# A change to a kernel

A Trainium2 kernel in raw Bass. Each change is traced through the code before it is run; then its result is given, and at the end why.

## The inputs

From the reference program:

~~~python
D_MODEL = 2048
BATCH = 1
SEQ = 256
DEPTH = 1
ATTN_WIDTH = D_MODEL // 2
HEAD_DIM_ATTN = 128
N_HEADS_ATTN = ATTN_WIDTH // HEAD_DIM_ATTN
DILATION_PATTERNS = ((128, 1), (512, 4), (2048, 16))
RET_WIDTH = D_MODEL // 2
N_HEADS_RET = 4
RET_V_DIM = RET_WIDTH // N_HEADS_RET
RET_QK_DIM = RET_V_DIM // 2
RET_CHUNK = 128
MIX_WIDTH = ATTN_WIDTH + RET_WIDTH
IN_SPLIT_SIZES = (ATTN_WIDTH, ATTN_WIDTH, ATTN_WIDTH, ATTN_WIDTH,
                  N_HEADS_RET * RET_QK_DIM, N_HEADS_RET * RET_QK_DIM, RET_WIDTH, RET_WIDTH)
IN_PROJ_WIDTH = sum(IN_SPLIT_SIZES)
IN_SPLIT_IDX = tuple(int(i) for i in np.cumsum(IN_SPLIT_SIZES)[:-1])
NORM_EPS = 1e-6
MASK_VALUE = -1e30
DEPTH_2 = 2
N_A = DEPTH_2 // 2
N_B = DEPTH_2 - N_A
A_QK_DIM = 128
A_V_DIM = 2 * A_QK_DIM
A_HEADS = D_MODEL // A_V_DIM
A_WIDTH = A_HEADS * A_V_DIM
B_HEAD_DIM = 128
B_HEADS = D_MODEL // B_HEAD_DIM
B_WIDTH = B_HEADS * B_HEAD_DIM
BLOCK = 128
NEG = -1e30
EPS = 1e-5
_drawn_inputs = setup_inputs
def setup_inputs(seed=0):
    out = dict(first_inputs(seed))
    for name, value in second_inputs(seed + 1).items():
        if name != "x":
            out[name + "_2"] = value
    return out
def setup_inputs(seed=0):
    import zlib
    import numpy as np
    out = dict(_drawn_inputs(seed))
    spreads = {}
    factors = {'norm_gain': 8.0,
     'b_ada': 3.62,
     'final_gain': 2.694,
     'b_mod_2': 5.839,
     'a_lam_k2_2': 8.0,
     'a_subln_g_2': 8.0,
     'kv_b_mod_2': 8.0}
    for name, (base, spread) in spreads.items():
        noise = np.random.default_rng([zlib.crc32(name.encode()), seed]).standard_normal(out[name].shape)
        drawn = base * np.exp(spread * noise) if base else spread * noise
        out[name] = __import__('jax').numpy.asarray(drawn.astype(out[name].dtype))
    for name, factor in factors.items():
        out[name] = (out[name] * factor).astype(out[name].dtype)
    return out
~~~

## The kernel

This version passes the check below. Parts that the changes do not touch are left out, as marked.

~~~python
import math
from contextlib import ExitStack
import numpy as np
import concourse.bass as bass
from concourse import mybir
F32 = mybir.dt.float32
F32R = mybir.dt.float32r
ALU = mybir.AluOpType
ACT = mybir.ActivationFunctionType
P = 128
D = 2048
SEQ = 256
TT = SEQ // P
KT = D // P
CHUNK = 512
STEP_KT = 2
STEPS = KT // STEP_KT
SLOTS = 8
LEAD = 4
GEMV_RING = 3
HEAD_RING = 5
TURN_BANKS = 4
TURNS = KT // 2
# ... lines 24 to 26 left out
FOX_HEADS = 16
HEAD = 128
WIDE = 256
QK_SCALE = HEAD ** -0.5
# ... lines 31 to 33 left out
NORM_EPS = 1e-6
EPS = 1e-5
LAM_INIT = 0.8 - 0.6 * math.exp(-0.3 * 0)
DN_ALPHA = (2.0 * 2) ** 0.25
(ADA_SHIFT, ADA_SCALE, ADA_GATE, A_SHIFT, A_SCALE, A_GATE, KV_SHIFT, KV_SCALE, B_SHIFT, B_SCALE,
# ... lines 39 to 45 stand in the diff
STEP_AT = {h: s for s, h in enumerate(STEP_HALVES)}
# ... lines 47 to 56 stand in the diff
SHORT = STEPS // 2
FIRST_PAIR = 2
HEAD_STEPS = 2 * HALF_KT
HEAD_TILES = 2 * KT
# ... lines 61 to 68 left out
VEC_FINAL = VEC_BIAS + MODS * KT
VEC_LN_G, VEC_LN_B = VEC_FINAL + KT, VEC_FINAL + 2 * KT
VECS = VEC_FINAL + 3 * KT
GATES = (ADA_GATE, A_GATE, B_GATE)
# ... lines 73 to 79 stand in the diff
        m, j = divmod(n - HEAD_STEPS, SHORT)
        return FIRST_ORDER[m], 0, m, j
# ... lines 82 to 112 left out
    for pair in range(PAIRS):
# ... lines 114 to 132 left out
def two_blocks(nc, a, out):
    UNITS = [DIL_HEADS + RET_HEADS, 2 * DIFF_HEADS, FOX_HEADS]
# ... lines 135 to 148 left out
        return 0 <= u < UNITS[layer] and not is_ret(layer, u) and (layer != 1 or u % 2 == 1)
    T = t_uses(UNITS, has_probs)
# ... lines 151 to 157 stand in the diff
        def sb(name, shape, dt=F32):
            return ctx.enter_context(nc.sbuf_tensor(name, shape, dt))
        def psum(name, shape):
            return ctx.enter_context(nc.psum_tensor(name, shape, F32))
        def sem(name):
            return ctx.enter_context(nc.semaphore(name))
# ... lines 164 to 169 stand in the diff
        with nc.sbuf_tensor("raw", [P, SLOTS, STEP_KT, CHUNK], F32) as raw:
            pass
        w_lo = sb("w_lo", [P, SLOTS, STEP_KT, CHUNK], F32R)
        gw = sb("gw", [P, GEMV_RING, D])
# ... lines 174 to 176 left out
        mod = sb("mod", [P, MODS, KT])
        scales = sb("scales", [P, 4, KT])
        kv_shift = sb("kv_shift", [P, KT])
        qk_t = sb("qk_t", [P, 2, 4 * P])
        probs = sb("probs", [P, 4 * 384])
        probs_t = sb("probs_t", [P, 2, 4 * P])
        bias = sb("bias", [P, 2, TT * SEQ])
        neg_max = sb("neg_max", [P, 4, TT])
        den = sb("den", [P, 4, TT])
        rden = sb("rden", [P, 4, TT])
        stats = sb("stats", [P, TT, 4, 6])
        moments = sb("moments", [P, TT, 2])
# ... lines 189 to 194 stand in the diff
        wf_hi = sb("wf_hi", [P, KT, FOX_HEADS], F32R)
        wf_lo = sb("wf_lo", [P, KT, FOX_HEADS], F32R)
        w_forget = probs[:, 512:512 + KT * FOX_HEADS].rearrange("p (k n) -> p k n", n=FOX_HEADS)
        ident = sb("ident", [P, P])
# ... lines 199 to 204 left out
        side = sb("side", [P, 2, CHUNK])
        banks = [psum(f"bank{i}", [P, CHUNK]) for i in range(8)]
        acc_banks, t_bank, s_banks, o_bank = banks[0:4], banks[4], banks[5:7], banks[7]
# ... lines 208 to 213 left out
        raw_landed = [sem(f"raw_landed{i}") for i in range(SLOTS)]
# ... lines 215 to 218 left out
        hi_ready = sem("hi_ready")
        lo_ready = sem("lo_ready")
        half_used = sem("half_used")
        parted = sem("parted")
        evacuated = sem("evacuated")
        gated = sem("gated")
        gate_stored = sem("gate_stored")
        gate_landed = sem("gate_landed")
        mod_ready = sem("mod_ready")
        tile_done = sem("tile_done")
# ... lines 229 to 236 left out
        summed = sem("summed")
        measured = sem("measured")
        gemv_used = sem("gemv_used")
        t_ready = sem("t_ready")
        t_free = sem("t_free")
        turned = sem("turned")
        turned_hi = sem("turned_hi")
        turned_lo = sem("turned_lo")
        shifted = sem("shifted")
# ... lines 246 to 257 left out
        scales_ready = sem("scales_ready")
# ... lines 259 to 266 left out
        normed = sem("normed")
        resid_ready = sem("resid_ready")
        var_ready = sem("var_ready")
        root_ready = sem("root_ready")
        squared = sem("squared")
# ... lines 272 to 277 stand in the diff
            eng.wait_ge(s, value)
        def decay_table(h):
            return area[:, K, h // 2, 1024 + (h % 2) * 512:1024 + (h % 2) * 512 + 512]
# ... lines 281 to 324 left out
        def turn_bank(m, r):
            return banks[4 + r % TURN_BANKS]
# ... lines 327 to 387 left out
        def _(pool):
# ... lines 389 to 406 left out
            def inverse_root(key):
                if key[0] == "head":
                    _, layer, u = key
                    n = HEAD_ROOTS[key]
                    pool.wait_ge(squared, TT * (n + 1))
                    nc.gpsimd.tensor_scalar(mean_sq[:], square_sums[:], 1.0 / WIDE, EPS if layer == 1 else NORM_EPS,
                                            ALU.mult, ALU.add).then_inc(meaned, 1)
                    pool.wait_ge(meaned, n + 1)
                elif key[0] == "x":
                    pool.wait_ge(consts_ready, 1)
                    pool.wait_ge(x_squared, TT)
# ... lines 418 to 431 stand in the diff
                for h in range(PAIR_STEPS):
                    for at, g in steps:
                        if h <= at < h + 1 and g + GEMV_RING < MODS * KT:
# ... lines 435 to 443 left out
            pool.wait_ge(raw_landed[1], 16)
# ... lines 445 to 453 left out
        def _(pe):
# ... lines 455 to 505 left out
            def turn_round(m, src, r):
                wait(pe, turned_lo, TURNS * (m - 1) + (r - TURN_BANKS + 1 if r >= TURN_BANKS else 0))
                bank = turn_bank(m, r)
                for k in range(2):
                    for tt in range(TT):
                        kt = 2 * r + k
                        last = nc.tensor.transpose(bank[:, k * SEQ + tt * P:k * SEQ + (tt + 1) * P],
                                                   src[:, tt, kt * P:(kt + 1) * P], ident[:])
                last.then_inc(turned, 1)
            def half(i, p0, c, j):
                if j == 0:
                    wait(pe, evacuated, i * 4 + (4 * p0 + 2 * c - 2))
                pe.wait_ge(lo_ready, i * 16 + (16 * p0 + STEPS * c + j + 1))
                products(c, j)
            def products(c, j):
                for k in range(STEP_KT):
# ... lines 522 to 537 stand in the diff
                    for j in range(STEPS - LEAD, STEPS):
                        if tt == 0:
                            pe.wait_ge(lo_ready, PAIR_STEPS * p + STEPS + j + 1)
                        for k in range(STEP_KT):
                            last = tile_products(1, j, k, tt)
                        if tt == TT - 1:
# ... lines 544 to 549 stand in the diff
                        for j in range(STEPS):
                            half(i, p0, c, j)
            def turn_and_pair(m, src, t_used):
                p = TURN_PAIR[m]
                pe.wait_ge(t_free, t_used)
                for r in range(TURN_BANKS):
                    turn_round(m, src, r)
                for c in range(2):
                    for j in range(STEPS):
                        if c == 0:
                            pe.wait_ge(turned_hi, TURNS * (m - 1) + j + 1)
                            pe.wait_ge(turned_lo, TURNS * (m - 1) + j + 1)
                        half(0, p, c, j)
                        if c == 0 and j < 2:
                            turn_round(m, src, TURN_BANKS + 2 * j)
                            turn_round(m, src, TURN_BANKS + 2 * j + 1)
# ... lines 566 to 677 left out
            for n in range(HEAD_STEPS, PAIR_STEPS * ATTENTION_PAIR[0]):
                short(n)
            attention_pair(4)
            attention_pair(5)
# ... lines 682 to 699 stand in the diff
            turn_and_pair(5, resid, T[("forget",)] + 1)
            attention_pair(24)
            attention_pair(25)
# ... lines 703 to 709 stand in the diff
            act.dma_start(ident[:], a["t_ident"]).then_inc(ident_landed, 16)
            def split_high(half, j, landed):
                b = j % LEAD
                act.wait_ge(raw_landed[j % SLOTS], landed)
                wait(act, half_used, half + (1 - LEAD))
                nc.scalar.copy(w_hi[:, b], raw[:, j % SLOTS]).then_inc(hi_ready, 1)
            def chunk_halves(i, scale, chunk, js):
                for j in js:
                    split_high(i * (STEPS * scale) + (STEPS * chunk + j), j,
                               i * (16 * scale) + 16 * (chunk + 1))
            def decay_powers(n):
                act.wait_ge(decay_ready, 1)
                act.wait_ge(head_lo, KT)
                wait(act, decay_used, n)
                nc.scalar.activation(side[:, 0], probs_t[:, 0], ACT.Exp, scale=decay[:, n:n + 1])
                nc.scalar.activation(side[:, 1], probs_t[:, 1], ACT.Exp,
                                     scale=decay[:, 4 + n:5 + n]).then_inc(decay_exped, 1)
            def keep(dst_of, scale):
                def copy_out(i, p0, c):
                    for tt in range(TT):
                        nc.scalar.activation(dst_of(i, p0, c, tt), acc_banks[2 * c + tt][:], ACT.Copy,
                                             scale=scale).then_inc(evacuated, 1)
                return copy_out
            def silu_gate(layer):
                def copy_out(i, p0, c):
                    for tt in range(TT):
# ... lines 736 to 741 stand in the diff
                    static = isinstance(i, int)
# ... lines 743 to 753 stand in the diff
                        log_sigmoid(1, TT * FOX_HEADS)
                    if copy_out and j == STEPS - 1:
                        act.wait_ge(half_used, i * 16 + (16 * p0 + h + 1))
                        copy_out(i, p0, c)
            def turn_plain(m):
                for r in range(TURNS):
                    act.wait_ge(turned, TURNS * (m - 1) + r + 1)
                    nc.scalar.copy(act_hi[:, 2 * r:2 * r + 2], banks[4 + r % TURN_BANKS][:].rearrange(
                        "p (k t) -> p k t", k=2)).then_inc(turned_hi, 1)
            def turn_scaled(m, n, shift):
                act.wait_ge(scales_ready, n)
                for r in range(TURNS):
                    turn_round(m, n, r, shift)
            def turn_round(m, n, r, shift):
                act.wait_ge(turned, TURNS * (m - 1) + r + 1)
                for k in range(2):
                    kt = 2 * r + k
                    last = nc.scalar.activation(act_hi[:, kt], turn_bank(m, r)[:, k * SEQ:(k + 1) * SEQ],
                                                ACT.Identity, scale=scales[:, n, kt:kt + 1],
                                                bias=shift[:, kt:kt + 1])
                last.then_inc(turned_hi, 1)
# ... lines 775 to 921 left out
            def keep_at(which, first, scale=1.0, col=0):
                return keep(lambda i, p0, c, tt: area[:, which, tt, bass.ds(
                    i * (2 * CHUNK) + (col + (2 * (p0 - first) + c) * CHUNK), CHUNK)], scale)
            def two_pairs(p0, copy_out):
                with act.Fori(0, 2) as i:
                    pair(i, p0, copy_out)
# ... lines 928 to 931 left out
            gate_rows_of(0)
            first_bias(1)
# ... lines 934 to 941 stand in the diff
            pair(0, 15, silu_gate(1))
            pair(0, 16, silu_gate(1))
            first_bias(2)
            turn_plain(3)
            gate_rows_of(1)
# ... lines 947 to 954 stand in the diff
            pair(0, 23, keep_at(Q, 23, QK_SCALE))
            pair(0, 24, keep_at(Q, 23, QK_SCALE))
# ... lines 957 to 964 left out
        def _(dve):
            chain = [0]
            def link(ins):
                chain[0] += 1
                ins.then_inc(dve_chain, 1)
                dve.wait_ge(dve_chain, chain[0])
            def chunk_halves(i, scale, chunk, js):
                for j in js:
# ... lines 973 to 978 stand in the diff
                nc.vector.tensor_tensor(w_lo[:, j % SLOTS], raw[:, j % SLOTS], w_hi[:, j % LEAD].bitcast(F32),
                                        ALU.subtract).then_inc(lo_ready, 1)
            def gemv_step(g):
# ... lines 982 to 985 left out
                nc.vector.tensor_tensor_reduce(out=w, in0=w, in1=c_act[:].rearrange("p (t n) -> p t n", t=TT),
                                               scale=1.0, scalar=0.0, op0=ALU.mult,
# ... lines 988 to 1080 left out
            def gate_y(layer):
                heads = ((4, 8, 10, 12), (2, 4, 6, 8), (4, 8, 12, 16))[layer]
                def take(i, p0, c):
                    p1 = p0 - GATE_PAIR[layer]
                    dve.wait_ge(finished, OUT0[layer] + heads[2 * p1 + c])
                    for tt in range(TT):
                        y = area[:, Q, tt, bass.ds(i * (2 * CHUNK) + (2 * p1 + c) * CHUNK, CHUNK)]
                        dve.wait_ge(evacuated, i * 4 + (4 * p0 + 2 * c + tt + 1))
                        nc.vector.tensor_tensor(y, y, side[:, tt], ALU.mult).then_inc(gated, 1)
                return take
            def add_out(layer):
                first = OUT_PAIR[layer]
                alpha = 1.0 if layer == 0 else DN_ALPHA
                def take(i, p0, c):
                    col = i * (2 * CHUNK) + (2 * (p0 - first) + c) * CHUNK
                    dve.wait_ge(half_used, i * 16 + (16 * p0 + STEPS * (c + 1)))
                    dve.wait_ge(gate_landed, 16 * (layer + 1))
                    for tt in range(TT):
                        nc.vector.tensor_tensor(side[:, tt], acc_banks[2 * c + tt][:], area[:, K, 0, bass.ds(col, CHUNK)],
                                                ALU.mult).then_inc(evacuated, 1)
                    for tt in range(TT):
                        x = resid[:, tt, bass.ds(col, CHUNK)]
# ... lines 1103 to 1108 stand in the diff
                                           resid[:, tt, bass.ds(col, CHUNK)]).then_inc(measured, 1)
                return take
            def last_out(i, p0, c):
                if c == 0:
                    add_out(2)(i, p0, c)
                    return
                gain, shift = row_places(2)
                half_row = [slice(n * D // 2, (n + 1) * D // 2) for n in range(2)]
# ... lines 1117 to 1123 stand in the diff
                                            ).then_inc(evacuated, 1)
                    dve.wait_ge(evacuated, 4 * p0 + 2 * c + tt + 1)
                    nc.vector.scalar_tensor_tensor(out=resid[:, tt, cols], in0=resid[:, tt, cols], scalar=DN_ALPHA,
# ... lines 1127 to 1133 stand in the diff
                    dve.wait_ge(rows_landed, 16 * 5)
                    for x in half_row:
# ... lines 1136 to 1142 stand in the diff
                                                       scalar=rstd[:, tt:tt + 1], in1=shift[:, x],
                                                       op0=ALU.mult, op1=ALU.add).then_inc(resid_ready, 1)
            def pair(p, take=None, last=False):
                gemv = gemv_steps(p)
                for h in range(PAIR_STEPS):
# ... lines 1148 to 1154 stand in the diff
                        if h <= at < h + 1:
                            gemv_step(g)
                            if g % KT == KT - 1:
                                finish_mod(g // KT)
                    if step:
                        values_step(*step)
                    if (p, h) == (FORGET_PAIR, FORGET_COPY):
                        dve.wait_ge(t_ready, T[("forget_rows",)] + 1)
                        for n, used in enumerate((forget_copied, t_free)):
                            cols = slice(n * P, (n + 1) * P)
# ... lines 1165 to 1168 left out
                    if (p, h) in NORM_ROW_AT:
                        norm_row(*NORM_ROW_AT[p, h])
# ... lines 1171 to 1176 stand in the diff
                    b = vecs[:, VEC_LN_B:VEC_LN_B + KT]
                    link(nc.vector.scalar_tensor_tensor(out=kv_shift[:], in0=mod[:, scale], scalar=1.0, in1=b,
                                                        op0=ALU.add, op1=ALU.mult))
                    link(nc.vector.tensor_tensor(kv_shift[:], kv_shift[:], shift, ALU.add))
                    shift = kv_shift[:]
                if gain is None:
                    nc.vector.tensor_scalar(scales[:, n], mod[:, scale], 1.0, None, ALU.add).then_inc(scales_ready, 1)
                else:
                    nc.vector.scalar_tensor_tensor(out=scales[:, n], in0=mod[:, scale], scalar=1.0,
# ... lines 1186 to 1193 stand in the diff
                    kt = 2 * r + k
                    nc.vector.tensor_scalar(side[:, r % 2, k * SEQ:(k + 1) * SEQ],
# ... lines 1196 to 1202 stand in the diff
                for r in range(TURNS):
                    dve.wait_ge(turned_hi, TURNS * (m - 1) + r + 1)
# ... lines 1205 to 1232 stand in the diff
                dve.wait_ge(rows_landed, 16 * (1, 3, 5)[layer])
                dve.wait_ge(normed, TT * layer + tt + 1)
                if layer == 0:
                    nc.vector.tensor_tensor(x, x, gain, ALU.mult).then_inc(resid_ready, 1)
                else:
                    link(nc.vector.tensor_tensor(x, x, gain, ALU.mult))
                    nc.vector.tensor_tensor(x, x, shift, ALU.add).then_inc(resid_ready, 1)
# ... lines 1240 to 1355 left out
            def make_lambda():
                for n in range(2):
                    nc.vector.tensor_tensor_reduce(
                        out=ls[:].rearrange("p a b -> p (a b)")[:, 0:HEAD], in0=probs[:, n * HEAD:(n + 1) * HEAD],
                        in1=probs[:, (2 + n) * HEAD:(3 + n) * HEAD], scale=1.0, scalar=0.0, op0=ALU.mult,
                        op1=ALU.add, accum_out=lam[:, n:n + 1]).then_inc(lam_products, 1)
# ... lines 1362 to 1366 left out
            def make_decay_table(h):
                dve.wait_ge(decay_exped, h + 1)
                nc.vector.tensor_tensor(decay_table(h), side[:, 0], side[:, 1], ALU.add).then_inc(decay_used, 1)
            head()
            front()
            pair(5, gate_y(0))
# ... lines 1373 to 1390 stand in the diff
            pair(23)
            pair(24)
# ... lines 1393 to 1399 left out
def weight_steps(inputs):
# ... lines 1401 to 1404 left out
    for n in range(HEAD_STEPS, FRONT_STEPS):
        q, kt0, _, j = short_of(n)
# ... lines 1407 to 1442 left out
~~~

## The check

Each version is built for the chip and then run in the instruction-level simulator with its race detector on. The run must end, and the outputs must be finite and agree with the reference within bounds. A version can fail by a data race, a semaphore race, a deadlock, NaN or inf, wrong values, a read of memory that it has not written, or a refusal by the build. The simulator fills memory that was never written with NaN and refuses most reads of bytes that still belong to an earlier tile.

## Change 1, to the kernel above

~~~diff
--- before.py
+++ after.py
@@ -39,7 +39,7 @@
  B_GATE) = range(11)
 MODS = 11
 PAIRS = 29
-PAIR_TILES = {2: 2, 3: 7, 4: 7, 5: 9, 6: 9, 7: 7, 8: 7, 9: 7, 10: 7, 11: 7, 12: 7, 13: 7, 14: 3, 15: 3, 16: 3, 17: 4,
+PAIR_TILES = {2: 2, 3: 7, 4: 7, 5: 9, 6: 10, 7: 8, 8: 5, 9: 7, 10: 7, 11: 7, 12: 7, 13: 7, 14: 3, 15: 3, 16: 3, 17: 4,
               18: 5, 19: 7, 20: 7, 21: 7, 22: 6, 23: 5, 24: 4, 25: 4, 26: 3}
 PAIR_STEPS = 2 * STEPS
 STEP_HALVES = (2, 5, 8, 11, 14, 17, 20, 23, 24, 26, 28, 30, 32, 34, 36, 38, 40, 42, 44, 46)
@@ -47,10 +47,14 @@
 ATTENTION_PAIR = (4, 14, 24)
 GATE_PAIR = (5, 15, 25)
 OUT_PAIR = (7, 17, 27)
+NORM_PAIR = (8, 18)
+TILE_ROUNDS = ((0, 0), (0, 1), (1, 0), (1, 1), (0, 2), (1, 2), (0, 3), (1, 3))
+TWICE = (1, 4)
 TURN_PAIR = (0, 7, 9, 17, 19, 23, 27)
 FORGET_PAIR = 22
 FORGET_COPY, FORGET_TURN, FORGET_SIGMOID = 4, 6, 11
 NORM_ROW_AT = {(10, 3): (0, 0), (10, 10): (0, 1), (20, 3): (1, 0), (20, 10): (1, 1)}
+SQUARES_AT = {(7, 11): 0, (8, 3): 1, (8, 11): 2}
 DECAYS_AT, LAMBDA_AT, C_AT = (3, 1), (3, 4), (5, 1)
 DECAY_TABLE_AT = {(3, 6): 0, (3, 8): 1, (3, 10): 2, (3, 12): 3}
 HALF_KT = KT // 2
@@ -73,7 +77,7 @@
 def gemv_steps(pair):
     n = PAIR_TILES.get(pair, 0)
     first = HEAD_TILES + sum(k for p, k in PAIR_TILES.items() if p < pair)
-    begin, end = {2: (10, 16), 4: (1, 12), 5: (4, 16)}.get(pair, (1, 14))
+    begin, end = {2: (10, 16), 4: (1, 12), 5: (4, 16), 8: (1, 9), 18: (1, 9)}.get(pair, (1, 14))
     return [(begin + i * ((end - begin) / n), first + i) for i in range(n)]
 def short_of(n):
     if n < SECOND_AT:
@@ -151,7 +155,7 @@
     ROOTS = [("x",)]
     for layer in range(3):
         ROOTS += [("head", layer, u) for u in range(UNITS[layer]) if is_normed(layer, u)]
-        ROOTS.append(("norm", layer))
+        ROOTS += [("norm", layer, tt) for tt in range(TT)]
     HEAD_ROOTS = {key: n for n, key in enumerate(k for k in ROOTS if k[0] == "head")}
     ROOTS = {key: n for n, key in enumerate(ROOTS)}
     with ExitStack() as ctx:
@@ -164,6 +168,9 @@
         resid = sb("resid", [P, TT, D])
         act_hi = sb("act_hi", [P, KT, SEQ], F32R)
         act_lo = sb("act_lo", [P, KT, SEQ], F32R)
+        with nc.sbuf_tensor("q_and_k", [P, 2, TT, D], F32), \
+                nc.sbuf_tensor("early_hi", [P, LEAD, STEP_KT, CHUNK], F32R) as early_hi:
+            pass
         area = sb("area", [P, 3, TT, D])
         Q, K, V = 0, 1, 2
         w_hi = sb("w_hi", [P, LEAD, STEP_KT, CHUNK], F32R)
@@ -189,6 +196,8 @@
         mean_sq = sb("mean_sq", [P, TT])
         square_sums = sb("square_sums", [P, TT])
         squares = sb("squares", [P, WIDE])
+        chunk_squares = sb("chunk_squares", [P, TT, 4])
+        most_squares = sb("most_squares", [P, TT])
         rstd = sb("rstd", [P, TT])
         minus_half = sb("minus_half", [P, TT])
         forget = sb("forget", [P, TT * FOX_HEADS])
@@ -272,6 +281,9 @@
         x_squared = sem("x_squared")
         x_meaned = sem("x_meaned")
         meaned = sem("meaned")
+        chunk_squared = sem("chunk_squared")
+        tile_shifted = sem("tile_shifted")
+        tile_twice = sem("tile_twice")
         def wait(eng, s, value):
             if isinstance(value, int) and value <= 0:
                 return
@@ -418,14 +430,13 @@
                     nc.gpsimd.tensor_scalar(mean_sq[:], square_sums[:], 1.0 / D, NORM_EPS,
                                             ALU.mult, ALU.add).then_inc(x_meaned, 1)
                     pool.wait_ge(x_meaned, 1)
-                elif key == ("norm", 2):
+                else:
+                    _, layer = key
                     for tt in range(TT):
-                        pool.wait_ge(var_ready, 2 + tt + 1)
+                        pool.wait_ge(var_ready, TT * layer + tt + 1)
                         nc.gpsimd.tensor_tensor(rstd[:, tt:tt + 1], mean_sq[:, tt:tt + 1], minus_half[:, tt:tt + 1],
                                                 ALU.pow).then_inc(root_ready, 1)
                     return
-                else:
-                    pool.wait_ge(var_ready, key[1] + 1)
                 nc.gpsimd.tensor_tensor(rstd[:], mean_sq[:], minus_half[:], ALU.pow).then_inc(root_ready, 1)
             def loads_after(pair):
                 steps = gemv_steps(pair)
@@ -522,16 +533,16 @@
                     for tt in range(TT):
                         last = tile_products(c, j, k, tt)
                 last.then_inc(half_used, 1)
-            def tile_products(c, j, k, tt):
+            def tile_products(c, j, k, tt, w=None):
                 kt = STEP_KT * j + k
+                w = w_hi[:, j % LEAD] if w is None else w
                 dst = acc_banks[2 * c + tt][:]
                 hi = act_hi[:, kt, tt * P:(tt + 1) * P]
                 lo = act_lo[:, kt, tt * P:(tt + 1) * P]
-                nc.tensor.matmul(dst, hi, w_hi[:, j % LEAD, k], start=(kt == 0), stop=False)
+                nc.tensor.matmul(dst, hi, w[:, k], start=(kt == 0), stop=False)
                 nc.tensor.matmul(dst, hi, w_lo[:, j % SLOTS, k], start=False, stop=False)
-                return nc.tensor.matmul(dst, lo, w_hi[:, j % LEAD, k], start=False, stop=(kt == KT - 1))
-            def last_pair():
-                p = PAIRS - 1
+                return nc.tensor.matmul(dst, lo, w[:, k], start=False, stop=(kt == KT - 1))
+            def tiled_pair(p):
                 for h in range(PAIR_STEPS - LEAD):
                     half(0, p, h // STEPS, h % STEPS)
                 for tt in range(TT):
@@ -544,6 +555,48 @@
                             last.then_inc(half_used, 1)
                     if tt == 0:
                         last.then_inc(tile_done, 1)
+            def tile_round(m, i):
+                tt, q = TILE_ROUNDS[i]
+                wait(pe, turned_lo, TURNS * (m - 1) + (i - TURN_BANKS + 1 if i >= TURN_BANKS else 0))
+                for k in range(4):
+                    kt = 4 * q + k
+                    last = nc.tensor.transpose(turn_bank(m, i)[:, k * P:(k + 1) * P],
+                                               resid[:, tt, kt * P:(kt + 1) * P], ident[:])
+                last.then_inc(turned, 1)
+            def normed_pair(m, layer):
+                p = TURN_PAIR[m]
+                done = TURNS * (m - 1)
+                def tile_step(j, tt):
+                    if tt == 0:
+                        pe.wait_ge(lo_ready, PAIR_STEPS * p + j + 1)
+                    for k in range(STEP_KT):
+                        last = tile_products(0, j, k, tt, early_hi[:, j])
+                    return last
+                pe.wait_ge(t_free, T["end", layer])
+                pe.wait_ge(normed, TT * layer + 1)
+                tile_round(m, 0)
+                tile_round(m, 1)
+                pe.wait_ge(evacuated, 4 * p - 2)
+                for j in range(LEAD):
+                    pe.wait_ge(turned_hi, done + j // 2 + 1)
+                    pe.wait_ge(turned_lo, done + j // 2 + 1)
+                    tile_step(j, 0)
+                    if j == 2:
+                        pe.wait_ge(normed, TT * layer + 2)
+                        tile_round(m, 2)
+                        tile_round(m, 3)
+                for j in range(LEAD):
+                    pe.wait_ge(turned_hi, done + 2 + j // 2 + 1)
+                    pe.wait_ge(turned_lo, done + 2 + j // 2 + 1)
+                    tile_step(j, 1).then_inc(half_used, 1)
+                    if j in (0, 2):
+                        tile_round(m, 4 + j)
+                        tile_round(m, 5 + j)
+                for h in range(LEAD, PAIR_STEPS):
+                    if h < STEPS:
+                        pe.wait_ge(turned_hi, done + 4 + 2 * (h // 2 - 1))
+                        pe.wait_ge(turned_lo, done + 4 + 2 * (h // 2 - 1))
+                    half(0, p, h // STEPS, h % STEPS)
             def pairs(p0, n):
                 with pe.Fori(0, n) as i:
                     for c in range(2):
@@ -682,18 +735,16 @@
             attention_pair(6)
             pe.wait_ge(gated, 8)
             turn_and_pair(1, area[:, Q], T["end", 0])
-            pairs(8, 1)
-            pe.wait_ge(normed, TT)
-            turn_and_pair(2, resid, T["end", 0])
+            tiled_pair(8)
+            normed_pair(2, 0)
             pairs(10, 4)
             attention_pair(14)
             attention_pair(15)
             attention_pair(16)
             pe.wait_ge(gated, 16)
             turn_and_pair(3, area[:, Q], T["end", 1])
-            pairs(18, 1)
-            pe.wait_ge(normed, 2 * TT)
-            turn_and_pair(4, resid, T["end", 1])
+            tiled_pair(18)
+            normed_pair(4, 1)
             pairs(20, 2)
             forget_pair()
             pe.wait_ge(resid_ready, 2 * TT)
@@ -703,7 +754,7 @@
             attention_pair(26)
             pe.wait_ge(gated, 24)
             turn_and_pair(6, area[:, Q], T["end", 2])
-            last_pair()
+            tiled_pair(PAIRS - 1)
         @block.scalar
         def _(act):
             act.dma_start(resid[:, 0], a["x"][0, 0:P]).then_inc(x_landed[0], 16)
@@ -736,6 +787,45 @@
                         wait(act, gated, i * 4 + (8 * layer + 4 * (p0 - GATE_PAIR[layer]) + 2 * c + tt - 1))
                         nc.scalar.activation(side[:, tt], acc_banks[2 * c + tt][:], ACT.Silu).then_inc(evacuated, 1)
                 return copy_out
+            def split_early(p, h):
+                act.wait_ge(raw_landed[h], 16 * (2 * p + 1))
+                nc.scalar.copy(early_hi[:, h], raw[:, h]).then_inc(hi_ready, 1)
+            def square_chunk(n):
+                act.wait_ge(summed, TT * (n + 1))
+                for tt in range(TT):
+                    wait(act, chunk_squared, TT * n + tt)
+                    nc.scalar.activation(probs_t[:, 0], resid[:, tt, n * CHUNK:(n + 1) * CHUNK], ACT.Square,
+                                         accum_out=chunk_squares[:, tt, n:n + 1]).then_inc(chunk_squared, 1)
+            def tile_round(m, n, i, shift):
+                act.wait_ge(turned, TURNS * (m - 1) + i + 1)
+                tt, q = TILE_ROUNDS[i]
+                for k in range(4):
+                    kt = 4 * q + k
+                    last = nc.scalar.activation(act_hi[:, kt, tt * P:(tt + 1) * P], turn_bank(m, i)[:, k * P:(k + 1) * P],
+                                                ACT.Identity, scale=scales[:, n, kt:kt + 1], bias=shift[:, kt:kt + 1])
+                last.then_inc(turned_hi, 1)
+                if i in TWICE:
+                    wait(act, turned_lo, TURNS * (m - 1) + TWICE[0] + 1 if i != TWICE[0] else TURNS * (m - 1))
+                    for k in range(4):
+                        kt = 4 * q + k
+                        last = nc.scalar.activation(probs_t[:, 1, k * P:(k + 1) * P], turn_bank(m, i)[:, k * P:(k + 1) * P],
+                                                    ACT.Identity, scale=scales[:, n, kt:kt + 1],
+                                                    bias=shift[:, kt:kt + 1])
+                    last.then_inc(tile_twice, 1)
+            def turn_tiles(m, n, shift):
+                act.wait_ge(scales_ready, n)
+                chunk = 2 * TURN_PAIR[m]
+                tile_round(m, n, 0, shift)
+                tile_round(m, n, 1, shift)
+                chunk_halves(0, 2, chunk, (4, 5))
+                tile_round(m, n, 2, shift)
+                tile_round(m, n, 3, shift)
+                tile_round(m, n, 4, shift)
+                chunk_halves(0, 2, chunk, (6,))
+                tile_round(m, n, 5, shift)
+                chunk_halves(0, 2, chunk, (7,))
+                tile_round(m, n, 6, shift)
+                tile_round(m, n, 7, shift)
             def pair(i, p0, copy_out, last=False):
                 for h in range(PAIR_STEPS):
                     c, j = h // STEPS, h % STEPS
@@ -743,11 +833,17 @@
                     step = steps_of(p0, h) if static else None
                     if step:
                         scores_step(*step)
-                    if not (last and h >= PAIR_STEPS - LEAD):
+                    if static and p0 in NORM_PAIR and h >= PAIR_STEPS - LEAD:
+                        split_early(p0 + 1, h + LEAD - PAIR_STEPS)
+                    elif static and p0 - 1 in NORM_PAIR and h < LEAD:
+                        pass
+                    elif not (last and h >= PAIR_STEPS - LEAD):
                         chunk_halves(i, 2, 2 * p0 + (h + LEAD) // STEPS, [(h + LEAD) % STEPS])
                     if step:
                         exp_step(*step)
                         values_step(*step)
+                    if static and (p0, h) in SQUARES_AT:
+                        square_chunk(SQUARES_AT[p0, h])
                     if static and (p0, h) == C_AT:
                         silu_of_c(2)
                     if static and (p0, h) == (FORGET_PAIR, FORGET_SIGMOID):
@@ -934,8 +1030,9 @@
             turn_plain(1)
             pair(0, 7, None)
             pair(0, 8, None)
-            turn_scaled(2, 1, mod[:, A_SHIFT])
-            two_pairs(9, keep_at(Q, 9, QK_SCALE))
+            turn_tiles(2, 1, mod[:, A_SHIFT])
+            pair(0, 9, keep_at(Q, 9, QK_SCALE))
+            pair(0, 10, keep_at(Q, 9, QK_SCALE))
             two_pairs(11, keep_at(K, 11))
             pair(0, 13, keep_at(V, 13))
             pair(0, 14, keep_at(V, 13))
@@ -947,8 +1044,9 @@
             norm_rows(1)
             pair(0, 17, None)
             pair(0, 18, None)
-            turn_scaled(4, 2, kv_shift[:])
-            two_pairs(19, keep_at(K, 19))
+            turn_tiles(4, 2, kv_shift[:])
+            pair(0, 19, keep_at(K, 19))
+            pair(0, 20, keep_at(K, 19))
             pair(0, 21, keep_at(V, 21))
             pair(0, 22, keep_at(V, 21))
             turn_scaled(5, 3, mod[:, B_SHIFT])
@@ -973,6 +1071,10 @@
                     dve.wait_ge(hi_ready, i * (STEPS * scale) + (STEPS * chunk + j + 1))
                     nc.vector.tensor_tensor(w_lo[:, j % SLOTS], raw[:, j % SLOTS],
                                             w_hi[:, j % LEAD].bitcast(F32), ALU.subtract).then_inc(lo_ready, 1)
+            def split_early(p, h):
+                dve.wait_ge(hi_ready, PAIR_STEPS * p + h + 1)
+                nc.vector.tensor_tensor(w_lo[:, h], raw[:, h], early_hi[:, h].bitcast(F32), ALU.subtract
+                                        ).then_inc(lo_ready, 1)
             def split_low(n):
                 j = n % STEPS
                 dve.wait_ge(hi_ready, n + 1)
@@ -1103,6 +1205,8 @@
                         dve.wait_ge(evacuated, i * 4 + (4 * p0 + 2 * c + tt + 1))
                         nc.vector.scalar_tensor_tensor(out=x, in0=x, scalar=alpha, in1=side[:, tt], op0=ALU.mult,
                                                        op1=ALU.add).then_inc(summed, 1)
+                    if layer == 0:
+                        return
                     for tt in range(TT):
                         dve.wait_ge(summed, i * 4 + (8 * layer + 4 * (p0 - first) + 2 * c + tt + 1))
                         nc.vector.bn_stats(stats[:, tt, 2 * (p0 - first) + c],
@@ -1117,7 +1221,7 @@
                 cols = slice(D - CHUNK, D)
                 for tt in range(TT):
                     if tt == 0:
-                        dve.wait_ge(tile_done, 1)
+                        dve.wait_ge(tile_done, 3)
                     else:
                         dve.wait_ge(half_used, PAIR_STEPS * PAIRS)
                     nc.vector.tensor_tensor(side[:, tt], acc_banks[2 * c + tt][:], area[:, K, 0, cols], ALU.mult
@@ -1127,7 +1231,7 @@
                                                    in1=side[:, tt], op0=ALU.mult, op1=ALU.add).then_inc(summed, 1)
                     dve.wait_ge(summed, 8 * 2 + 6 + tt + 1)
                     nc.vector.bn_stats(stats[:, tt, 3], resid[:, tt, cols]).then_inc(measured, 1)
-                    dve.wait_ge(measured, 8 * 2 + 6 + tt + 1)
+                    dve.wait_ge(measured, TT + 8 + 6 + tt + 1)
                     link(nc.vector.bn_aggr(moments[:, tt], stats[:, tt]))
                     nc.vector.tensor_scalar(mean_sq[:, tt:tt + 1], moments[:, tt, 1:2], EPS, None, ALU.add
                                             ).then_inc(var_ready, 1)
@@ -1136,7 +1240,7 @@
                         nc.vector.scalar_tensor_tensor(out=resid[:, tt, x], in0=resid[:, tt, x],
                                                        scalar=moments[:, tt, 0:1], in1=gain[:, x],
                                                        op0=ALU.subtract, op1=ALU.mult).then_inc(normed, 1)
-                    dve.wait_ge(root_ready, ROOTS[("norm", 2)] + tt + 1)
+                    dve.wait_ge(root_ready, ROOTS["norm", 2, tt] + 1)
                     for n, x in enumerate(half_row):
                         dve.wait_ge(normed, 2 * TT + 2 * tt + n + 1)
                         nc.vector.scalar_tensor_tensor(out=resid[:, tt, x], in0=resid[:, tt, x],
@@ -1148,7 +1252,12 @@
                     step = steps_of(p, h)
                     if step:
                         scores_step(*step)
-                    if not (last and h >= PAIR_STEPS - LEAD):
+                    if p in NORM_PAIR and h >= PAIR_STEPS - LEAD:
+                        if h < PAIR_STEPS - 1:
+                            split_early(p + 1, h + LEAD - PAIR_STEPS)
+                    elif p - 1 in NORM_PAIR and h < LEAD:
+                        pass
+                    elif not (last and h >= PAIR_STEPS - LEAD):
                         chunk_halves(0, 2, 2 * p + (h + LEAD) // STEPS, [(h + LEAD) % STEPS])
                     finish_late(p, h)
                     for at, g in gemv:
@@ -1171,6 +1280,10 @@
                     if take and h % STEPS == STEPS - 1:
                         take(0, p, h // STEPS)
             def turn_scaled(m, n, shift, scale):
+                shift = scale_turn(n, shift, scale)
+                for r in range(TURNS):
+                    turn_round(m, n, r, shift)
+            def scale_turn(n, shift, scale):
                 gain = {0: VEC_GAIN, 1: VEC_FINAL, 2: VEC_LN_G}.get(n)
                 dve.wait_ge(mod_ready, scale - 1)
                 if n == 2:
@@ -1186,8 +1299,7 @@
                                                    in1=vecs[:, gain:gain + KT], op0=ALU.add, op1=ALU.mult
                                                    ).then_inc(scales_ready, 1)
                 dve.wait_ge(scales_ready, n)
-                for r in range(TURNS):
-                    turn_round(m, n, r, shift)
+                return shift
             def turn_round(m, n, r, shift):
                 dve.wait_ge(turned_hi, TURNS * (m - 1) + r + 1)
                 for k in range(2):
@@ -1196,7 +1308,7 @@
                                             turn_bank(m, r)[:, k * SEQ:(k + 1) * SEQ],
                                             scales[:, n, kt:kt + 1], shift[:, kt:kt + 1], ALU.mult, ALU.add
                                             ).then_inc(shifted, 1)
-                dve.wait_ge(shifted, 2 * (TURNS * (n - 1) + r + 1))
+                dve.wait_ge(shifted, 2 * (r + 1))
                 nc.vector.tensor_tensor(act_lo[:, 2 * r:2 * r + 2], side[:, r % 2].rearrange("p (k t) -> p k t", k=2),
                                         act_hi[:, 2 * r:2 * r + 2].bitcast(F32), ALU.subtract).then_inc(turned_lo, 1)
             def turn_plain(m):
@@ -1205,28 +1317,116 @@
                     nc.vector.tensor_tensor(act_lo[:, 2 * r:2 * r + 2],
                                             banks[4 + r % TURN_BANKS][:].rearrange("p (k t) -> p k t", k=2),
                                             act_hi[:, 2 * r:2 * r + 2].bitcast(F32), ALU.subtract).then_inc(turned_lo, 1)
-            def root_mean_square(key, eps):
-                link(nc.vector.tensor_tensor(mean_sq[:], moments[:, :, 0], moments[:, :, 0], ALU.mult))
-                nc.vector.scalar_tensor_tensor(out=mean_sq[:], in0=mean_sq[:], scalar=eps, in1=moments[:, :, 1],
-                                               op0=ALU.add, op1=ALU.add).then_inc(var_ready, 1)
-            def measure(layer):
-                dve.wait_ge(measured, 4 * TT * (layer + 1))
-                nc.vector.bn_aggr(moments[:, 0], stats[:, 0])
-                link(nc.vector.bn_aggr(moments[:, 1], stats[:, 1]))
+            def square_most():
+                dve.wait_ge(chunk_squared, 3 * TT)
+                link(nc.vector.tensor_tensor(most_squares[:], chunk_squares[:, :, 0], chunk_squares[:, :, 1], ALU.add))
+                link(nc.vector.tensor_tensor(most_squares[:], most_squares[:], chunk_squares[:, :, 2], ALU.add))
+                link(nc.vector.tensor_scalar(most_squares[:], most_squares[:], 1.0 / D, NORM_EPS, ALU.mult, ALU.add))
+            def norm_tiles(layer, m, n, shift, scale):
+                p0 = NORM_PAIR[layer]
+                cols = slice(D - CHUNK, D)
+                x = resid[:, :, cols]
+                steps = PAIR_STEPS * (p0 + 1)
                 if layer == 0:
-                    root_mean_square(("norm", layer), NORM_EPS)
-                else:
-                    nc.vector.tensor_scalar(mean_sq[:], moments[:, :, 1], EPS, None, ALU.add).then_inc(var_ready, 1)
-            def norm(layer):
-                measure(layer)
-                dve.wait_ge(root_ready, ROOTS[("norm", layer)] + 1)
-                for tt in range(TT):
-                    x, r = resid[:, tt], rstd[:, tt:tt + 1]
+                    square_most()
+                shift = scale_turn(n, shift, scale)
+                dve.wait_ge(gate_landed, 16 * (layer + 1))
+                def gate_tile(tt):
+                    if tt == 0:
+                        dve.wait_ge(tile_done, layer + 1)
+                    else:
+                        dve.wait_ge(half_used, steps)
+                    nc.vector.tensor_tensor(side[:, tt], acc_banks[2 + tt][:], area[:, K, 0, cols], ALU.mult
+                                            ).then_inc(evacuated, 1)
+                def sum_tile(tt):
+                    dve.wait_ge(evacuated, 4 * p0 + 2 + tt + 1)
+                    nc.vector.scalar_tensor_tensor(out=x[:, tt], in0=x[:, tt], scalar=DN_ALPHA if layer else 1.0,
+                                                   in1=side[:, tt], op0=ALU.mult, op1=ALU.add).then_inc(summed, 1)
+                def measure_tile(tt):
+                    dve.wait_ge(summed, 8 * layer + 6 + tt + 1)
                     if layer == 0:
-                        nc.vector.tensor_scalar(x, x, r, None, ALU.mult).then_inc(normed, 1)
+                        wait(dve, measured, tt)
+                        nc.vector.tensor_tensor_reduce(out=probs_t[:, 0], in0=x[:, tt], in1=x[:, tt], scale=1.0,
+                                                       scalar=0.0, op0=ALU.mult, op1=ALU.add,
+                                                       accum_out=chunk_squares[:, tt, 3:4]).then_inc(measured, 1)
                     else:
-                        nc.vector.tensor_scalar(x, x, moments[:, tt, 0:1], r, ALU.subtract, ALU.mult
+                        nc.vector.bn_stats(stats[:, tt, 3], x[:, tt]).then_inc(measured, 1)
+                def spread_tile(tt):
+                    if layer == 0:
+                        dve.wait_ge(measured, tt + 1)
+                        nc.vector.scalar_tensor_tensor(out=mean_sq[:, tt:tt + 1], in0=chunk_squares[:, tt, 3:4],
+                                                       scalar=1.0 / D, in1=most_squares[:, tt:tt + 1], op0=ALU.mult,
+                                                       op1=ALU.add).then_inc(var_ready, 1)
+                    else:
+                        dve.wait_ge(measured, TT + 6 + tt + 1)
+                        link(nc.vector.bn_aggr(moments[:, tt], stats[:, tt]))
+                        nc.vector.tensor_scalar(mean_sq[:, tt:tt + 1], moments[:, tt, 1:2], EPS, None, ALU.add
+                                                ).then_inc(var_ready, 1)
+                def norm_tile(tt):
+                    dve.wait_ge(root_ready, ROOTS["norm", layer, tt] + 1)
+                    y, r = resid[:, tt], rstd[:, tt:tt + 1]
+                    if layer == 0:
+                        nc.vector.tensor_scalar(y, y, r, None, ALU.mult).then_inc(normed, 1)
+                    else:
+                        nc.vector.tensor_scalar(y, y, moments[:, tt, 0:1], r, ALU.subtract, ALU.mult
                                                 ).then_inc(normed, 1)
+                ours = [i for i in range(TURNS) if i not in TWICE]
+                def shift_round(i):
+                    dve.wait_ge(turned, TURNS * (m - 1) + i + 1)
+                    _, q = TILE_ROUNDS[i]
+                    for k in range(4):
+                        kt = 4 * q + k
+                        last = nc.vector.tensor_scalar(side[:, ours.index(i) % 2, k * P:(k + 1) * P],
+                                                       turn_bank(m, i)[:, k * P:(k + 1) * P], scales[:, n, kt:kt + 1],
+                                                       shift[:, kt:kt + 1], ALU.mult, ALU.add)
+                    last.then_inc(tile_shifted, 1)
+                def low_round(i):
+                    tt, q = TILE_ROUNDS[i]
+                    dve.wait_ge(turned_hi, TURNS * (m - 1) + i + 1)
+                    if i in TWICE:
+                        dve.wait_ge(tile_twice, len(TWICE) * layer + TWICE.index(i) + 1)
+                        full = probs_t[:, 1]
+                    else:
+                        dve.wait_ge(tile_shifted, len(ours) * layer + ours.index(i) + 1)
+                        full = side[:, ours.index(i) % 2]
+                    tile = (slice(None), slice(4 * q, 4 * q + 4), slice(tt * P, (tt + 1) * P))
+                    nc.vector.tensor_tensor(act_lo[tile], full.rearrange("p (k t) -> p k t", k=4),
+                                            act_hi[tile].bitcast(F32), ALU.subtract).then_inc(turned_lo, 1)
+                def whole_round(i):
+                    if i in ours:
+                        shift_round(i)
+                    low_round(i)
+                gate_tile(0)
+                sum_tile(0)
+                measure_tile(0)
+                spread_tile(0)
+                split_early(p0 + 1, LEAD - 1)
+                norm_tile(0)
+                gate_tile(1)
+                shift_round(0)
+                sum_tile(1)
+                low_round(0)
+                measure_tile(1)
+                spread_tile(1)
+                low_round(1)
+                norm_tile(1)
+                chunk = 2 * p0 + 2
+                chunk_halves(0, 2, chunk, (4,))
+                whole_round(2)
+                whole_round(3)
+                whole_round(4)
+                whole_round(5)
+                chunk_halves(0, 2, chunk, (5, 6))
+                whole_round(6)
+                whole_round(7)
+                chunk_halves(0, 2, chunk, (7,))
+            def to_norm(layer, m, n, shift, scale):
+                def take(i, p0, c):
+                    if c == 0:
+                        add_out(layer)(i, p0, c)
+                    else:
+                        norm_tiles(layer, m, n, shift, scale)
+                return take
             def norm_row(layer, tt):
                 gain, shift = row_places(layer)
                 x = resid[:, tt]
@@ -1373,18 +1573,14 @@
             pair(6, gate_y(0))
             turn_plain(1)
             pair(7, add_out(0))
-            pair(8, add_out(0))
-            norm(0)
-            turn_scaled(2, 1, mod[:, A_SHIFT], A_SCALE)
+            pair(8, to_norm(0, 2, 1, mod[:, A_SHIFT], A_SCALE))
             for p in range(9, 15):
                 pair(p)
             pair(15, gate_y(1))
             pair(16, gate_y(1))
             turn_plain(3)
             pair(17, add_out(1))
-            pair(18, add_out(1))
-            norm(1)
-            turn_scaled(4, 2, mod[:, KV_SHIFT], KV_SCALE)
+            pair(18, to_norm(1, 4, 2, mod[:, KV_SHIFT], KV_SCALE))
             for p in range(19, 23):
                 pair(p)
             turn_scaled(5, 3, mod[:, B_SHIFT], B_SCALE)
~~~

### Trace

1. Hunks in order.
 - Constants: `PAIR_TILES` for 6, 7, 8; new `NORM_PAIR`, `TILE_ROUNDS`, `TWICE`, `SQUARES_AT`.
 - `gemv_steps`: pairs 8 and 18 end at 9.
 - `ROOTS`: one norm key per tile.
 - SBUF: `early_hi` placed behind a released `q_and_k`; small `chunk_squares`, `most_squares`.
 - Semaphores: `chunk_squared`, `tile_shifted`, `tile_twice`.
 - Pool: norm roots per tile.
 - PE: `tile_products` takes `w`; `last_pair` becomes `tiled_pair`; new `tile_round` and `normed_pair`; calls for 8/9 and 18/19.
 - ACT: `split_early`, `square_chunk`, `tile_round`, `turn_tiles`; branches in `pair`; calls.
 - DVE: `split_early`; `add_out` without statistics for layer 0; new `last_out` counts; `scale_turn`; `shifted` count; `norm_tiles`, `to_norm`; calls.

2. Gemv counts. Pairs 6, 7, 8 held 9+7+7 = 23 tiles and now hold 10+8+5 = 23, so the totals for later pairs stay. Pair 8 spreads 5 tiles over steps 1 to 9.

3. Where does `early_hi` lie? `q_and_k` is 2·2·2048·4 = 32768 bytes and `early_hi` is 4·2·512·4 = 16384, in all 49152. `area` is 3·2·2048·4 = 49152, from the same start. So `early_hi` covers `area[:, V]`. V is next written by `keep_at(V, 13)`, after pair 9 has been evacuated, and layer 0's attention ends before `pe.wait_ge(gated, 8)`. The overlap is between dead and live spans. The two small tensors hold 40 bytes a partition.

4. Is `w_lo[:, h]` free when `split_early(9, h)` refills it? Slot h held step 136+h, pair 8's c=1, j=h. At h=11 of pair 8, ACT splits step 143 with `wait(act, half_used, half + (1 - LEAD))`, that is 140, so steps up to 139 are done. DVE waits `hi_ready` at 16·9+h+1 = 145+h, which comes after that ACT wait. Slots 0 to 3 (steps 136 to 139) are free.

5. `raw_landed[h]` at 16·(2·9+1) = 304 equals the old 16·(chunk+1) with chunk 18. `hi_ready` at 145+h matches 8·18+h+1. The counts agree.

6. `tiled_pair(8)`: halves 0 to 11 bring `half_used` to 128+12 = 140. Then tt=0 increments `tile_done` to 1, and the tt=1 pass raises `half_used` to 144. DVE's `gate_tile(0)` waits for `tile_done` 1 and `gate_tile(1)` for `half_used` 144. Pair 18 gives 2 and pair 28 gives 3, as `last_out` expects.

7. Square chunks: `square_chunk(0)` at (7, 11) needs `summed` 2, given at pair 7 h=7; n=1 at (8, 3) needs 4, given at pair 7 h=15; n=2 at (8, 11) needs 6, given at pair 8 h=7. `square_most` waits for `chunk_squared` 6. All are supplied earlier in order.

8. Roots: `_, layer = key` needs a two-part key. The calling lines on the Pool are left out, and the old code also compared with `("norm", 2)`, so nothing printed shows a three-part key being passed. Each norm now increments `root_ready` twice, as `ROOTS` counts.

9. Entering pair 9 (m=2, `done` = 8·1 = 8). DVE norms tile 0, `normed` is 1, and PE runs `tile_round(2, 0)` and `tile_round(2, 1)`. It then waits `evacuated` 34, which pair 8's c=0 supplies (32+2). ACT in `turn_tiles` runs rounds 0 and 1, so `turned_hi` is 10. Round 1 also writes `probs_t[:, 1]`, waiting only on `turned_lo` 8, which turn 1 reached. DVE low rounds 0 and 1 bring `turned_lo` to 10. PE's `tile_step(0..3, 0)` need `turned_hi` at 9, 9, 10, 10 and `lo_ready` 145 to 148; `split_early(9, 3)` in `norm_tiles` gives the last. All of these proceed.

10. What does ACT do after round 1? `chunk_halves(0, 2, chunk, (4, 5))` with `chunk = 2 * TURN_PAIR[m]` = 18. For j=4, `half` = 8·18+4 = 148, and `split_high` does `wait(act, half_used, half + (1 - LEAD))`, that is `half_used` ≥ 145. The count so far is 144 (step 6). Who makes it 145? In `normed_pair` the first loop calls `tile_step(j, 0)` with no increment; the first is `tile_step(j, 1).then_inc(half_used, 1)` at j=0 in the second loop.

11. What does PE need before that? `pe.wait_ge(turned_hi, done + 2 + j // 2 + 1)` = 11. ACT's `turned_hi` stands at 10; the eleventh increment is in `tile_round(m, n, 2, shift)`, which stands after the `chunk_halves` of j=4 and 5 in ACT's own order. So ACT waits for PE's step 144 on tile 1, and PE waits for ACT's round 2. ACT's queue is strict FIFO per the Trainium skill's PSUM page, so round 2 cannot pass the blocked split.

12. Can anything else break the cycle? The ring slot that j=4 would fill is `w_hi[:, 0]`, last used by step 140 and already free, because steps 144 to 147 live in `early_hi`. But the wait counts steps, not slots: it still asks for 145. No other printed PE code between `tiled_pair(8)` and the second loop increments `half_used`. DVE meanwhile finishes `norm_tile(1)` and stops in `chunk_halves(0, 2, chunk, (4,))` at `hi_ready` 149, which ACT has not given; it supplies neither semaphore. All three engines stand still.

13. Does some lower threshold arise for `i`? `i` is 0 and `scale` is 2, so `half` = 0·16+148. `wait` skips only for values at or below 0. The threshold of 145 stands.

14. Remaining places, briefly. `turn_round` now waits `shifted` at 2·(r+1); `turn_scaled(5, ...)` is the only printed DVE caller, so its count from zero agrees. `measured` gains 2 in layer 0 and 8 in layer 1: `TT + 8 + 6 + tt + 1` matches. Pair 19 repeats the cycle of step 11 with 160+1, were it reached.

15. Weighing: the cycle in steps 10 and 11 depends on no timing, as every schedule reaches ACT's `half_used` 145 and PE's `turned_hi` 11. No race was found ahead of it, and the hidden Pool callers are only a possibility. The forecast is that the run stops at pair 9 in a deadlock.

Verdict before the run: it deadlocks (chance of passing: 3 in 100).

### Result

The version failed with a data race.

~~~text
PsumBankConflict: PSUM bank conflict (core 0): Activation READ(bank4) and the earlier DVE READ(bank4) both use PSUM bank 4, partitions 0-31, and nothing orders them: the earlier instruction is DVE instruction #521 and engine Activation is only synchronized with DVE instructions through #516.
Prior Instruction I-10717 : DVE TensorScalarPtr out=[dt.float32@side_set+384:[[1024, 128], [1, 128]]] in=[dt.float32@bank4_set+384:[[512, 128], [1, 128]], dt.float32@scales_set+19:[[64, 128], [1, 1]], dt.float32@mod_set+51:[[176, 128], [1, 1]]] op0=AluOpType.mult reverse0=False op1=AluOpType.add reverse1=False apply_transpose=False is_tensor_scalar_addr=False is_scalar_tensor_tensor=False is_tensor_tensor_scan=False negate_second_output=False  update:S[tile_shifted]++1
Current Instruction I-8190 : ACT Activation wait:S[turned]>=9 out=[dt.float32r@act_hi_set:[[4096, 128], [1, 128]]] in=[dt.float32@bank4_set:[[512, 128], [1, 128]], dt.float32@mod_set+48:[[176, 128], [1, 1]], dt.float32@scales_set+16:[[64, 128], [1, 1]], 0] func=ActivationFunctionType.Identity 
~~~

## Trying a fix

The message names Activation's first `tile_round(2, 1, 0, shift)` read of bank 4, waiting only `turned` ≥ 9, and DVE instruction #521, the last `shift_round(0)` read of that bank. Activation is synchronized with DVE only through #516. The new `shift_round` also waits only for `turned`, so neither reader orders the other; the Trainium skill's PSUM page forbids even two such reads together. `shift_round` needs `turned_hi`, as `turn_round` had. That covers every round in `ours`, at both norms; `TWICE` rounds have no DVE bank read.
Steps 10 and 11 hold too: with `half_used` at 144, step 148 waits for 145 while PE needs round 2. Its `w_hi` slot was last used by step 140, so 141 suffices. The four splits in `turn_tiles` need a distance of `2 * LEAD`.

~~~diff
--- before.py
+++ after.py
@@ -760,13 +760,13 @@
             act.dma_start(resid[:, 0], a["x"][0, 0:P]).then_inc(x_landed[0], 16)
             act.dma_start(ident[:], a["t_ident"]).then_inc(ident_landed, 16)
-            def split_high(half, j, landed):
+            def split_high(half, j, landed, ahead=LEAD):
                 b = j % LEAD
                 act.wait_ge(raw_landed[j % SLOTS], landed)
-                wait(act, half_used, half + (1 - LEAD))
+                wait(act, half_used, half + (1 - ahead))
                 nc.scalar.copy(w_hi[:, b], raw[:, j % SLOTS]).then_inc(hi_ready, 1)
-            def chunk_halves(i, scale, chunk, js):
+            def chunk_halves(i, scale, chunk, js, ahead=LEAD):
                 for j in js:
                     split_high(i * (STEPS * scale) + (STEPS * chunk + j), j,
-                               i * (16 * scale) + 16 * (chunk + 1))
+                               i * (16 * scale) + 16 * (chunk + 1), ahead)
             def decay_powers(n):
                 act.wait_ge(decay_ready, 1)
@@ -818,11 +818,11 @@
                 tile_round(m, n, 0, shift)
                 tile_round(m, n, 1, shift)
-                chunk_halves(0, 2, chunk, (4, 5))
+                chunk_halves(0, 2, chunk, (4, 5), 2 * LEAD)
                 tile_round(m, n, 2, shift)
                 tile_round(m, n, 3, shift)
                 tile_round(m, n, 4, shift)
-                chunk_halves(0, 2, chunk, (6,))
+                chunk_halves(0, 2, chunk, (6,), 2 * LEAD)
                 tile_round(m, n, 5, shift)
-                chunk_halves(0, 2, chunk, (7,))
+                chunk_halves(0, 2, chunk, (7,), 2 * LEAD)
                 tile_round(m, n, 6, shift)
                 tile_round(m, n, 7, shift)
@@ -1373,5 +1373,5 @@
                 ours = [i for i in range(TURNS) if i not in TWICE]
                 def shift_round(i):
-                    dve.wait_ge(turned, TURNS * (m - 1) + i + 1)
+                    dve.wait_ge(turned_hi, TURNS * (m - 1) + i + 1)
                     _, q = TILE_ROUNDS[i]
                     for k in range(4):
~~~

Each `shift_round` now follows Activation's reads of its bank, and `turned_hi` depends on `turned`, so PE's write stays ordered too. The splits of steps 148 to 151 ask for `half_used` 141 to 144, which `tiled_pair(8)` supplies, so round 2 can follow; pair 19 has the same counts sixteen-fold ten higher. No space changes. The remaining risk is a left-out user of `area[:, V]` beneath `early_hi`, or a left-out wait on the weight loads. Chance of passing: 66 in 100.

The patched version passed the check.

The pass confirms the whole patch: the bank conflict is gone and neither norm deadlocks. No run tested the `2 * LEAD` hunk alone, and nothing was run on a chip. The patch cures the fault and keeps the tiled turn. It gives up the overlap of DVE's `shift_round` with ACT's reads of the same round. For pair 19 the four splits ask for 301 to 304, that is 160 more. The `turned_hi` wait in `low_round` is now redundant for rounds in `ours`.

## Why change 1 failed

The deciding rule, that unordered accesses of two engines to one bank are refused even when both are reads, comes from the message. The Trainium skill's PSUM page agrees: ScalarE and VectorE reads of one bank and quadrant at once raise `PSUM_COLLISION`, and colliding reads mostly return wrong data. Before the change, `turn_round` waited for ACT's increment ahead of DVE's bank read; in the failing version that wait stands only in `low_round`, after the read. A run on the chip in which the two reads overlap would raise that error and could return wrong data.

The trace in hindsight. Step 9 went wrong. It follows "DVE low rounds 0 and 1" and omits the `shift_round(0)` that `norm_tiles` issues before `low_round(0)`. No step visited `shift_round`, so its bank read was never set beside ACT's. Step 15's "No race was found ahead of it" rested on that gap. Comparing the two `turned` waits, with the old `turn_round` wait as the contrast, would have shown it.

The deadlock of steps 10 and 11 recounts correctly, but no run showed it: the checker stopped at round 0, before the splits of j=4 and 5. The patched version removes it together with the race. Step 15 erred in ranking the deadlock first. Step 14's "160+1" is also wrong: pair 19 begins at step 16·19 = 304, so the same wait there would ask for 304+1 = 305.

To carry over. When a change lets a second engine start its PSUM read from the producer's semaphore instead of from the first reader's, check every pair of engines that read one bank, since two reads of one bank and quadrant that nothing orders conflict as well.
